# A change to a kernel

A Trainium2 kernel in Tile for eight cores. Each change is traced through the code before it is run; then its result is given, and at the end why.

## The inputs

From the reference program:

~~~python
D_MODEL = 2048
BATCH = 1
SEQ = 256
DEPTH = 1
CHUNK = 64
EPS = 1e-6
M_HEADS = 8
M_QK_DIM = 128
M_V_DIM = D_MODEL // M_HEADS
M_CONV = 4
M_QK = M_HEADS * M_QK_DIM
M_V = M_HEADS * M_V_DIM
A_HEADS = 32
A_KV_HEADS = 4
A_HEAD_DIM = D_MODEL // A_HEADS
A_Q = A_HEADS * A_HEAD_DIM
A_KV = A_KV_HEADS * A_HEAD_DIM
WINDOW = 128
WINDOW_CHUNKS = WINDOW // CHUNK
P_HEADS = 8
P_KEYS = 128
P_EXPERTS = P_KEYS * P_KEYS
P_TOPK = 16
P_QDIM = 256
P_HALF = P_QDIM // 2
P_TOKEN_BLOCK = 128
IN_SPLITS = (M_QK, M_QK, M_V, M_V, M_HEADS, M_HEADS, A_Q, A_KV, A_KV, D_MODEL, D_MODEL)
N_IN = M_QK * 2 + M_V * 2 + M_HEADS * 2 + A_Q + A_KV * 2 + D_MODEL * 2
kernel_name = "hybrid_mlstm_swa_sink_peer_block"
_drawn_inputs = setup_float32
def setup_float32(seed: int = 0) -> dict:
    key = jax.random.key(0)
    ks = jax.random.split(key, 20)
    f32 = jnp.float32
    L = DEPTH
    def nrm(k, shape, scale):
        return jax.random.normal(k, shape, f32) * scale
    return {
        'x': jax.random.normal(ks[0], (BATCH, SEQ, D_MODEL), f32),
        'norm1_w': 1.0 + nrm(ks[1], (L, D_MODEL), 0.02),
        'w_in': nrm(ks[2], (L, D_MODEL, N_IN), D_MODEL ** -0.5),
        'conv_w': nrm(ks[3], (L, M_CONV, 2 * M_QK), M_CONV ** -0.5),
        'b_igate': nrm(ks[4], (L, M_HEADS), 0.1),
        'b_fgate': 3.0 + 3.0 * jax.random.uniform(ks[5], (L, M_HEADS), f32),
        'mlstm_norm_w': 1.0 + nrm(ks[6], (L, M_V_DIM), 0.02),
        'q_norm_w': 1.0 + nrm(ks[7], (L, A_HEAD_DIM), 0.02),
        'k_norm_w': 1.0 + nrm(ks[8], (L, A_HEAD_DIM), 0.02),
        'sinks': nrm(ks[9], (L, A_HEADS), 0.5),
        'w_proj_m': nrm(ks[10], (L, M_V, D_MODEL), M_V ** -0.5),
        'w_proj_a': nrm(ks[11], (L, A_Q, D_MODEL), A_Q ** -0.5),
        'w_out': nrm(ks[12], (L, D_MODEL, D_MODEL), D_MODEL ** -0.5),
        'norm2_w': 1.0 + nrm(ks[13], (L, D_MODEL), 0.02),
        'w_peer_q': nrm(ks[14], (L, D_MODEL, P_HEADS * P_QDIM), D_MODEL ** -0.5),
        'sub_keys': nrm(ks[15], (L, 2, P_KEYS, P_HALF), P_HALF ** -0.5),
        'expert_u': nrm(ks[16], (L, P_EXPERTS, D_MODEL), D_MODEL ** -0.5),
        'expert_v': nrm(ks[17], (L, P_EXPERTS, D_MODEL), P_HEADS ** -0.5),
    }
def setup_float32(seed=0):
    import zlib
    import numpy as np
    out = dict(_drawn_inputs(seed))
    spreads = {}
    factors = {'b_igate': 64.0,
     'mlstm_norm_w': 10.242,
     'q_norm_w': 8.0,
     'k_norm_w': 7.537,
     'sinks': 8.0,
     'norm2_w': 8.895}
    for name, (base, spread) in spreads.items():
        noise = np.random.default_rng([zlib.crc32(name.encode()), seed]).standard_normal(out[name].shape)
        drawn = base * np.exp(spread * noise) if base else spread * noise
        out[name] = __import__('jax').numpy.asarray(drawn.astype(out[name].dtype))
    for name, factor in factors.items():
        out[name] = (out[name] * factor).astype(out[name].dtype)
    return out
def setup_inputs():
    return {k: jnp.asarray(v).astype(jnp.bfloat16) for k, v in setup_float32(0).items()}
~~~

## The kernel

This version passes the check below.

~~~python
from contextlib import ExitStack
from concourse import mybir
import concourse.bass as bass
ACT = mybir.ActivationFunctionType
ALU = mybir.AluOpType
AX = mybir.AxisListType
BF = mybir.dt.bfloat16
HF = mybir.dt.float16
F32 = mybir.dt.float32
U16 = mybir.dt.uint16
GROUPS = [list(range(8))]
EPS = 1e-6
KB = 1024
def input_shard_spec():
    ax = ("core_a", "core_b", "hbm")
    return {
        "expert_u": (None, ax, None),
        "expert_v": (None, ax, None),
        "w_proj_m": (None, None, ax),
        "w_proj_a": (None, None, ax),
        "w_peer_q": (None, None, ax),
        "sinks": (None, ax),
        "b_igate": (None, ax),
        "b_fgate": (None, ax),
    }
def kernel(tc, ins, outs):
    nc = tc.nc
    V, A, PE, PL, SP = nc.vector, nc.scalar, nc.tensor, nc.gpsimd, nc.sync
    out = outs[0]
    es = ExitStack()
    big = es.enter_context(tc.sbuf_pool(name="big", bufs=1))
    cst = es.enter_context(tc.sbuf_pool(name="cst", bufs=1))
    ptr = es.enter_context(tc.psum_pool(name="ptr", bufs=2))
    pmm = es.enter_context(tc.psum_pool(name="pmm", bufs=6))
    def at(shape, dt, kb, name):
        return big.tile(shape, dt, name=name, offset=int(kb * KB))
    cur = {"scr": 35 * KB}
    def scr(shape, dt, name, zone="scr"):
        n = 1
        for d in shape[1:]:
            n *= d
        n *= 4 if dt == F32 else 2
        n = (n + 31) // 32 * 32
        o = cur[zone]
        cur[zone] = o + n
        return big.tile(shape, dt, name=name, offset=o)
    def mm(name="mm", shape=(128, 512), dt=F32):
        return pmm.tile(list(shape), dt, name=name, tag="mm")
    def trt(shape, name="tr", dt=HF):
        return ptr.tile(list(shape), dt, name=name, tag="tr")
    ET = mybir.EngineType
    SYNC = mybir.DependencyInfo(mybir.DependencyClass.Sync, mybir.DependencyReason.DATA)
    def after(inst, dep):
        tc.add_manual_dep(getattr(inst, "ins", inst), getattr(dep, "ins", dep).name, SYNC, reason="load order")
        return inst
    pid = nc.partition_id()
    es.enter_context(tc.manual_schedule(engines={ET.PE, ET.Activation, ET.DVE, ET.SP, ET.Pool}))
    uT = [at([128, 8, 4, 32, 2], BF, 4 * j, f"uT{j}") for j in range(16)]
    us = {}
    wqk = at([128, 16, 256], BF, 64, "wqk")
    wvm = at([128, 16, 256], BF, 72, "wvm")
    wom = at([128, 16, 256], BF, 80, "wom")
    wqa = at([128, 16, 256], BF, 88, "wqa")
    wkv = at([128, 16, 128], BF, 96, "wkv")
    wif = at([128, 16, 16], BF, 100, "wif")
    wg = [at([128, 16, 256], BF, 100.5, "wgm"), at([128, 16, 256], BF, 108.5, "wga")]
    xt = at([128, 2, 2048], BF, 128, "xt")
    xnT = at([128, 16, 256], HF, 136, "xnT")
    hall = [at([128, 8, 512], HF, 144, "hmall"), at([128, 8, 512], HF, 152, "haall")]
    wpj = [at([128, 16, 256], BF, 160, "wpm"), at([128, 16, 256], BF, 168.5, "wpa")]
    xown = cst.tile([128, 2, 256], BF, name="xown")
    xh = xt[:].bitcast(HF)
    ident = cst.tile([128, 128], BF, name="ident")
    idh = cst.tile([128, 128], HF, name="idh")
    identf = cst.tile([128, 128], F32, name="identf")
    onesf = cst.tile([128, 128], F32, name="onesf")
    tri = scr([128, 128], F32, "tri")
    mbig = scr([128, 128], BF, "mbig")
    io2 = cst.tile([128, 128, 2], HF, name="io2")
    io16 = cst.tile([128, 16], HF, name="io16")
    epst = cst.tile([128, 1], F32, name="epst")
    stg = scr([16, 128], BF, "stg")
    stgb = scr([16, 128], BF, "stgb")
    smol = cst.tile([128, 6], BF, name="smol")
    skn = scr([128, 2, 128], BF, "skn")
    zer = scr([128, 128], BF, "zer")
    V.memset(ident[:], 0.0)
    V.memset(zer[:], 0.0)
    V.memset(stgb[:], 0.0)
    V.memset(epst[:], EPS)
    V.memset(onesf[:], 1.0)
    V.memset(mbig[:], 0.0)
    xin = ins["x"][0].rearrange("(b p) d -> p b d", p=128)
    win = ins["w_in"][0].rearrange("(k p) c -> p k c", p=128)
    kp = lambda ap: ap.rearrange("(k p) c -> p k c", p=128)
    uin = ins["expert_u"][0].rearrange("(j p) d -> p j d", p=128)
    vin = ins["expert_v"][0].rearrange("(j p) d -> p j d", p=128)
    def uload(j):
        us[j] = at([128, 8, 512], BF, 117 if j % 2 == 0 else 184.5, f"us{j}")
        src = ins["expert_u"][0][256 * j:256 * j + 256, :].rearrange("(g y) (a d) -> a y g d", y=32, a=4)
        return [SP.dma_start(out=us[j][32 * a:32 * a + 32, :, :], in_=src[a]) for a in range(4)]
    def ut(j):
        for h in range(2):
            V.transpose(out=uT[2 * j + h][:].rearrange("p b g y m -> p g b (y m)").bitcast(F32),
                        in_=us[j][:, 4 * h:4 * h + 4, :].bitcast(F32).rearrange("p g (b x) -> p g b x", x=32))
    SP.dma_start(out=xt[:, 0, :], in_=xin[:, 0, :])
    SP.dma_start(out=xt[:, 1, :], in_=xin[:, 1, :])
    A.preload_act_table_set("natural_log_exp_and_others")
    A.dma_start(out=stg[:], in_=ins["norm1_w"][0].rearrange("(k p) -> k p", p=128))
    A.dma_start(out=stgb[4:12, :], in_=ins["conv_w"][0].rearrange("j (a c) -> j a c", a=2)[:, :, bass.ds(pid * 128, 128)])
    A.dma_start(out=stgb[12:13, 0:64], in_=ins["q_norm_w"][0:1, :])
    A.dma_start(out=stgb[13:14, 0:64], in_=ins["k_norm_w"][0:1, :])
    PL.affine_select(out=ident[:], in_=ident[:], pattern=[[-1, 128]], compare_op=ALU.not_equal, fill=1.0, base=0, channel_multiplier=1)
    PL.dma_start(out=smol[:, 0:1], in_=ins["b_igate"][0].partition_broadcast(128))
    PL.dma_start(out=smol[:, 1:2], in_=ins["b_fgate"][0].partition_broadcast(128))
    PL.dma_start(out=smol[:, 2:6], in_=ins["sinks"][0].partition_broadcast(128))
    n2row = scr([1, 256], BF, "n2row")
    PL.dma_start(out=n2row[:].rearrange("o (a c) -> o a c", a=4), in_=ins["norm2_w"].rearrange("o (a r c) -> o a r c", a=4, r=8)[:, :, bass.ds(pid, 1), :].rearrange("o a r c -> o a (r c)"))
    PL.dma_start(out=stgb[2:4, :], in_=ins["mlstm_norm_w"][0].rearrange("(k p) -> k p", p=128))
    SP.dma_start(out=wif[:], in_=win[:, :, 6144:6160])
    SP.dma_start(out=wqa[:], in_=win[:, :, bass.ds(pid * 256 + 6160, 256)])
    kvh = pid // 2
    SP.dma_start(out=wkv[:, :, 0:64], in_=win[:, :, bass.ds(kvh * 64 + 8208, 64)])
    SP.dma_start(out=wkv[:, :, 64:128], in_=win[:, :, bass.ds(kvh * 64 + 8464, 64)])
    SP.dma_start(out=wqk[:, :, 0:128], in_=win[:, :, bass.ds(pid * 128, 128)])
    SP.dma_start(out=wqk[:, :, 128:256], in_=win[:, :, bass.ds(pid * 128 + 1024, 128)])
    SP.dma_start(out=wvm[:], in_=win[:, :, bass.ds(pid * 256 + 2048, 256)])
    SP.dma_start(out=wom[:], in_=win[:, :, bass.ds(pid * 256 + 4096, 256)])
    SP.dma_start(out=wg[1][:], in_=win[:, :, bass.ds(pid * 256 + 10768, 256)])
    SP.dma_start(out=wg[0][:], in_=win[:, :, bass.ds(pid * 256 + 8720, 256)])
    SP.dma_start(out=skn[:], in_=ins["sub_keys"][0].rearrange("c k h -> k c h"))
    for b in range(2):
        SP.dma_start(out=xown[:, b, :].rearrange("p (a c) -> p a c", a=4), in_=xin[:, b, :].rearrange("p (a r c) -> p a r c", a=4, r=8)[:, :, bass.ds(pid, 1), :].rearrange("p a r c -> p a (r c)"))
    uload(0)
    SP.dma_start(out=wpj[1][:], in_=kp(ins["w_proj_a"][0]))
    SP.dma_start(out=wpj[0][:], in_=kp(ins["w_proj_m"][0]))
    PL.affine_select(out=tri[:], in_=onesf[:], pattern=[[1, 128]], compare_op=ALU.is_ge, fill=0.0, base=0, channel_multiplier=-1)
    PL.affine_select(out=mbig[:], in_=mbig[:], pattern=[[1, 128]], compare_op=ALU.is_ge, fill=1e30, base=0, channel_multiplier=-1)
    PL.iota(io2[:], pattern=[[1, 128], [0, 2]], base=0, channel_multiplier=0, allow_small_or_imprecise_dtypes=True)
    PL.iota(io16[:], pattern=[[1, 16]], base=0, channel_multiplier=0, allow_small_or_imprecise_dtypes=True)
    dmy = cst.tile([128, 8], F32, name="dmy")
    ss = cst.tile([128, 2, 2], F32, name="ss")
    sst = cst.tile([128, 2], F32, name="sst")
    lg = cst.tile([128, 2], F32, name="lg")
    rs1 = cst.tile([128, 2], F32, name="rs1")
    jnk = at([128, 1024], BF, 178.5, "jnk")
    jnk2 = at([128, 1024], BF, 60, "jnk2")
    V.tensor_copy(idh[:], ident[:])
    jnk3 = at([128, 1024], BF, 62, "jnk3")
    for b in range(2):
        A.activation(jnk[:], xt[:, b, 0:1024], ACT.Square, accum_out=ss[:, b, 0:1])
        V.scalar_tensor_tensor(out=(jnk2, jnk3)[b][:], in0=xt[:, b, 1024:2048], scalar=1.0, in1=xt[:, b, 1024:2048], op0=ALU.mult, op1=ALU.mult, accum_out=ss[:, b, 1:2])
        V.tensor_tensor(out=sst[:, b:b + 1], in0=ss[:, b, 0:1], in1=ss[:, b, 1:2], op=ALU.add)
        A.activation(lg[:, b:b + 1], sst[:, b:b + 1], ACT.Ln, scale=1.0 / 2048, bias=epst[:])
        A.activation(rs1[:, b:b + 1], lg[:, b:b + 1], ACT.Exp, scale=-0.5)
    for b in range(2):
        V.tensor_scalar(out=xh[:, b, :], in0=xt[:, b, :], scalar1=rs1[:, b:b + 1], scalar2=None, op0=ALU.mult)
    wu = mm("wu")
    NW = 44
    for i in range(NW):
        PE.matmul(wu[:, 0:128], lhsT=ident[:], rhs=(ident if i == 0 else zer)[:], start=(i == 0), stop=(i == NW - 1))
    vt = trt([128, 16], "vt", BF)
    PE.transpose(vt[:], stg[:], ident[0:16, 0:16])
    vec = cst.tile([128, 32], F32, name="vec")
    V.tensor_copy(vec[:, 0:16], vt[:])
    for q in range(8):
        t = trt([128, 2, 256], "xtr")
        for kk in range(2):
            k = 2 * q + kk
            for b in range(2):
                PE.transpose(t[:, kk, b * 128:b * 128 + 128], xh[:, b, k * 128:k * 128 + 128], idh[:])
        for kk in range(2):
            k = 2 * q + kk
            if q not in (1, 3, 6):
                V.tensor_scalar(out=xnT[:, k, :], in0=t[:, kk, :], scalar1=vec[:, k:k + 1], scalar2=None, op0=ALU.mult)
            else:
                A.mul(xnT[:, k, :], t[:, kk, :], vec[:, k:k + 1])
    V.tensor_copy(identf[:], wu[:, 0:128])
    io1 = cst.tile([128, 16, 2], HF, name="io1")
    V.tensor_copy(io1[:], io2[:, bass.ds(pid * 16, 16), :])
    def nat(o, w, lo=0, n=128):
        for k in range(16):
            PE.matmul(o, lhsT=xnT[:, k, lo:lo + n], rhs=w[:, k, :], start=(k == 0), stop=(k == 15))
    def trn(o, w, c0):
        for k in range(16):
            PE.matmul(o, lhsT=w[:, k, c0:c0 + 128], rhs=xnT[:, k, :], start=(k == 0), stop=(k == 15))
    class Exchange:
        def __init__(self, *dsts):
            self.dsts = dsts
            self.cm = tc.collective(replica_groups=GROUPS, shared_outs=list(dsts), sems=len(dsts))
            self.cc = self.cm.__enter__()
            self.mark = PL.memset(dmy[:], 0.0)
            self.n = 0
        def send(self, src, pat="R p f -> S p R f", a2a=False):
            i = self.n
            self.n += 1
            r = self.cc.sems[i]
            kw = {"rearrange": pat} if a2a else {"repeat": pat}
            inc = self.cc.remote_dma_broadcast_einops(self.dsts[i], src, remote_sem=r, **kw)
            self.cc.wait_inc(r, inc, acquire=[self.dsts[i]])
            if self.n == len(self.dsts):
                self.cm.__exit__(None, None, None)
    gp = mm("gp")
    for b in range(2):
        nat(gp[:, b * 16:b * 16 + 16], wif, b * 128)
    gt = cst.tile([128, 2, 2], F32, name="gt")
    for j in range(2):
        V.tensor_scalar(out=gt[:, j, :], in0=gp[:, 0:32].rearrange("p (b c) -> p b c", b=2)[:, :, bass.ds(pid + 8 * j, 1)].rearrange("p b c -> p (b c)"),
                        scalar1=smol[:, j:j + 1], scalar2=None, op0=ALU.add)
    fab = cst.tile([128, 2], F32, name="fab")
    V.scalar_tensor_tensor(out=fab[:], in0=gt[:, 1, :], scalar=-1.0, in1=gt[:, 1, :], op0=ALU.mult, op1=ALU.max)
    A.activation(fab[:], fab[:], ACT.Exp, scale=-1.0)
    A.activation(fab[:], fab[:], ACT.Ln, bias=1.0)
    lf = cst.tile([128, 2], F32, name="lf")
    V.scalar_tensor_tensor(out=lf[:], in0=gt[:, 1, :], scalar=0.0, in1=fab[:], op0=ALU.min, op1=ALU.subtract)
    qp = mm("qp")
    for b in range(2):
        nat(qp[:, b * 256:b * 256 + 256], wqa, b * 128)
    sq = scr([128, 512], F32, "sq")
    A.activation(sq[:], qp[:], ACT.Square)
    n10 = cst.tile([128, 10], F32, name="n10")
    V.tensor_reduce(out=n10[:, 0:8], in_=sq[:].rearrange("p (a d) -> p a d", d=64), axis=AX.X, op=ALU.add)
    Fp = mm("Fp")
    PE.matmul(Fp[:, 0:1], lhsT=tri[:], rhs=lf[:, 0:1], start=True, stop=True)
    PE.matmul(Fp[:, 1:2], lhsT=onesf[:], rhs=lf[:, 0:1], start=True, stop=False)
    PE.matmul(Fp[:, 1:2], lhsT=tri[:], rhs=lf[:, 1:2], start=False, stop=True)
    Fs = cst.tile([128, 2], F32, name="Fs")
    V.tensor_copy(Fs[:], Fp[:, 0:2])
    av = cst.tile([128, 2], F32, name="av")
    V.tensor_tensor(out=av[:], in0=gt[:, 0, :], in1=Fs[:], op=ALU.subtract)
    kv = mm("kv")
    for b in range(2):
        nat(kv[:, b * 128:b * 128 + 128], wkv, b * 128)
    nat(kv[:, 256:320], wkv[:, :, 64:128], 64)
    ar = mm("ar")
    for b in range(2):
        PE.transpose(ar[0:1, b * 128:b * 128 + 128], av[:, b:b + 1], identf[:])
    vt2 = trt([128, 16], "vt2", BF)
    PE.transpose(vt2[:], stgb[:], ident[0:16, 0:16])
    V.tensor_copy(vec[:, 16:32], vt2[:])
    n2p = trt([128, 2, 2], "n2p", BF)
    for m in range(2):
        PE.transpose(n2p[:, m, 0:1], n2row[:].rearrange("o (q m) -> o m q", m=2)[:, m, :], ident[0:1, 0:1])
    V.tensor_copy(vec[:, 16:18], n2p[:, :, 0])
    kqs = cst.tile([64, 1], F32, name="kqs")
    V.scalar_tensor_tensor(out=kqs[:], in0=vec[0:64, 28:29], scalar=0.125, in1=vec[0:64, 29:30], op0=ALU.mult, op1=ALU.mult)
    mln = cst.tile([128, 2], F32, name="mln")
    V.tensor_scalar(out=mln[:], in0=vec[:, 18:20], scalar1=0.5, scalar2=None, op0=ALU.mult)
    cdg = at([128, 8, 128], BF, 176.5, "cdg")
    for j in range(8):
        V.tensor_scalar(out=cdg[:, j, :], in0=ident[:], scalar1=vec[:, 20 + 2 * (j % 4) + j // 4:21 + 2 * (j % 4) + j // 4], scalar2=None, op0=ALU.mult)
    j4 = scr([128, 64], BF, "j4")
    for b in range(2):
        A.activation(j4[:], kv[:, b * 128:b * 128 + 64], ACT.Square, accum_out=n10[:, 8 + b:9 + b])
    A.activation(n10[:], n10[:], ACT.Ln, scale=1.0 / 64, bias=epst[:])
    A.activation(n10[:], n10[:], ACT.Exp, scale=-0.5)
    arow = scr([1, 256], F32, "arow")
    V.tensor_copy(arow[:], ar[0:1, 0:256])
    mrow = scr([1, 256], F32, "mrow")
    V.tensor_tensor_scan(out=mrow[:], data0=arow[:], data1=arow[:], initial=0.0, op0=ALU.max, op1=ALU.max)
    kn = scr([128, 2, 64], HF, "kn")
    for b in range(2):
        V.tensor_scalar(out=kn[:, b, :], in0=kv[:, b * 128:b * 128 + 64], scalar1=n10[:, 8 + b:9 + b], scalar2=None, op0=ALU.mult)
    qn = scr([128, 8, 64], HF, "qn")
    V.tensor_tensor(out=qn[:], in0=qp[:].rearrange("p (a d) -> p a d", d=64), in1=n10[:, 0:8].unsqueeze(2).to_broadcast([128, 8, 64]), op=ALU.mult)
    vd = scr([128, 3, 2, 64], HF, "vd")
    for j, c0 in ((0, 64), (1, 256), (2, 192)):
        A.copy(vd[:, j, :, :], kv[:, c0:c0 + 64].unsqueeze(1).to_broadcast([128, 2, 64]))
    qk = mm("qk")
    trn(qk[:, 0:256], wqk, 0)
    Mb = mm("Mb")
    PE.matmul(Mb[:, 0:128], lhsT=onesf[0:1, :], rhs=mrow[:, 0:128], start=True, stop=False)
    PE.matmul(Mb[:, 0:128], lhsT=ident[:], rhs=mbig[:], start=False, stop=True)
    PE.matmul(Mb[:, 128:256], lhsT=onesf[0:1, :], rhs=mrow[:, 128:256], start=True, stop=True)
    PE.matmul(Mb[:, 256:384], lhsT=onesf[0:1, :], rhs=mrow[:, 128:256], start=True, stop=False)
    PE.matmul(Mb[:, 256:384], lhsT=ident[:], rhs=mbig[:], start=False, stop=True)
    for b in range(2):
        PE.matmul(Mb[:, 384 + b:385 + b], lhsT=mrow[:, b * 128:b * 128 + 128], rhs=onesf[0:1, 0:1], start=True, stop=True)
    kt = trt([64, 256], "kt")
    for b in range(2):
        PE.transpose(kt[:, b * 128:b * 128 + 128], kn[:, b, :], idh[:])
    kTa = scr([64, 256], HF, "kTa")
    V.tensor_scalar(out=kTa[:], in0=kt[:], scalar1=kqs[:], scalar2=None, op0=ALU.mult)
    qt = trt([64, 4, 256], "qt")
    for h in range(4):
        for b in range(2):
            PE.transpose(qt[:, h, b * 128:b * 128 + 128], qn[:, b * 4 + h, :], idh[:])
    qTa = scr([64, 4, 256], HF, "qTa")
    V.tensor_copy(qTa[:], qt[:])
    flo = cst.tile([128, 2], F32, name="flo")
    V.scalar_tensor_tensor(out=flo[:], in0=Mb[:, 384:386], scalar=-1.0, in1=Fs[:], op0=ALU.mult, op1=ALU.subtract)
    V.tensor_scalar(out=flo[:], in0=flo[:], scalar1=20.0, scalar2=None, op0=ALU.min)
    A.activation(flo[:], flo[:], ACT.Exp)
    DT = scr([128, 384], F32, "DT")
    A.activation(DT[:, 0:256], Mb[:, 0:256], ACT.Exp, scale=-1.0, bias=av[:, 0:1])
    A.activation(DT[:, 256:384], Mb[:, 256:384], ACT.Exp, scale=-1.0, bias=av[:, 1:2])
    trn(qk[:, 256:512], wqk, 128)
    cin = scr([128, 2, 259], HF, "cin")
    V.memset(cin[:, :, 0:3], 0.0)
    V.tensor_copy(cin[:, :, 3:259], qk[:].rearrange("p (a t) -> p a t", a=2))
    pes = []
    for b in range(2):
        Lp = mm("Lp")
        L = Lp[:].rearrange("p (h s) -> p h s", h=4)
        for h in range(4):
            if b == 0:
                PE.matmul(L[:, h, :], lhsT=qTa[:, h, 0:128], rhs=kTa[:, 0:128], start=True, stop=True)
            else:
                PE.matmul(L[0:64, h, :], lhsT=qTa[:, h, 128:192], rhs=kTa[:, 64:192], start=True, stop=True)
                PE.matmul(L[64:128, h, :], lhsT=qTa[:, h, 192:256], rhs=kTa[:, 128:256], start=True, stop=True)
        if b == 0:
            V.memset(L[0:64, :, 64:128], -1e30)
        mx = scr([128, 4], F32, f"mx{b}")
        V.tensor_reduce(out=mx[:], in_=L, axis=AX.X, op=ALU.max)
        V.tensor_tensor(out=mx[:], in0=mx[:], in1=smol[:, 2:6], op=ALU.max)
        se = scr([128, 4], F32, f"se{b}")
        V.tensor_tensor(out=se[:], in0=smol[:, 2:6], in1=mx[:], op=ALU.subtract)
        V.tensor_scalar(out=mx[:], in0=mx[:], scalar1=-1.0, scalar2=None, op0=ALU.mult)
        pe = scr([128, 4, 128], HF, f"pe{b}")
        zz = scr([128, 4], F32, f"zz{b}")
        for h in range(4):
            A.activation(pe[:, h, :], L[:, h, :], ACT.Exp, bias=mx[:, h:h + 1], accum_out=zz[:, h:h + 1])
        A.activation(se[:], se[:], ACT.Exp)
        pes.append((pe, zz, se))
    vau = scr([128, 2, 257], HF, "vau")
    V.memset(vau[:, :, 256:257], 1.0)
    vp = mm("vp")
    nat(vp[:, 0:256], wvm, 0)
    cv = mm("cv")
    for a in range(2):
        for j in range(4):
            PE.matmul(cv[:, a * 256:a * 256 + 256], lhsT=cdg[:, 4 * a + j, :], rhs=cin[:, a, j:j + 256], start=(j == 0), stop=(j == 3))
    th = scr([128, 512], F32, "th")
    A.activation(th[:], cv[:], ACT.Tanh, scale=0.5)
    for b in range(2):
        pe, zz, se = pes[b]
        V.tensor_tensor(out=zz[:], in0=zz[:], in1=se[:], op=ALU.add)
        V.reciprocal(zz[:], zz[:])
        for h in range(4):
            V.tensor_scalar(out=pe[:, h, :], in0=pe[:, h, :], scalar1=zz[:, h:h + 1], scalar2=None, op0=ALU.mult)
    qkT = scr([128, 512], HF, "qkT")
    V.scalar_tensor_tensor(out=qkT[:], in0=th[:], scalar=1.0, in1=cv[:], op0=ALU.add, op1=ALU.mult)
    nat(vp[:, 256:512], wvm, 128)
    hT = [scr([128, 512], HF, "hmT"), scr([128, 512], HF, "haT")]
    pTs = []
    for b in range(2):
        pe = pes[b][0]
        pt = trt([128, 4, 128], "pt")
        for h in range(4):
            PE.transpose(pt[:, h, :], pe[:, h, :], idh[:])
        pT = scr([128, 4, 128], HF, f"pT{b}")
        V.tensor_copy(pT[:], pt[:])
        pTs.append(pT)
    A.copy(vau[:, :, 0:256], vp[:].rearrange("p (b c) -> p b c", b=2))
    op_ = mm("op")
    nat(op_[:, 0:256], wom, 0)
    for b in range(2):
        pT = pTs[b]
        Op = mm("Op")
        O = Op[:].rearrange("p (h t) -> p h t", h=4)
        if b == 0:
            PE.matmul(Op[:], lhsT=vd[:, 0, :, :], rhs=pT[:], start=True, stop=True)
        else:
            PE.matmul(O[:, :, 0:64], lhsT=vd[:, 1, :, :], rhs=pT[:, :, 0:64], start=True, stop=True)
            PE.matmul(O[:, :, 64:128], lhsT=vd[:, 2, :, :], rhs=pT[:, :, 64:128], start=True, stop=True)
        for e in range(2):
            eng = V.tensor_copy if e else A.copy
            eng(hT[1][e * 64:e * 64 + 64, :].rearrange("p (j t) -> p j t", j=2)[:, :, b * 128:b * 128 + 128],
                Op[e * 64:e * 64 + 64, :].rearrange("p (j e t) -> p j e t", j=2, e=2)[:, :, e, :])
    x_ha = Exchange(hall[1][:])
    x_ha.send(hT[1][:])
    x_hm = Exchange(hall[0][:])
    Sp = mm("Sp")
    PE.matmul(Sp[:, 0:256], lhsT=qkT[:, 256:384], rhs=qkT[:, 0:256], start=True, stop=True)
    PE.matmul(Sp[:, 256:384], lhsT=qkT[:, 384:512], rhs=qkT[:, 128:256], start=True, stop=True)
    PT = scr([128, 384], HF, "PT")
    V.scalar_tensor_tensor(out=PT[:], in0=Sp[:, 0:384], scalar=0.25 * 128 ** -0.5, in1=DT[:], op0=ALU.mult, op1=ALU.mult)
    nat(op_[:, 256:512], wom, 128)
    so = scr([128, 512], F32, "so")
    A.activation(so[:], op_[:], ACT.Tanh, scale=0.5)
    V.tensor_scalar(out=so[:], in0=so[:], scalar1=1.0, scalar2=None, op0=ALU.add)
    hn = scr([128, 512], HF, "hn")
    st4 = cst.tile([128, 2, 4], F32, name="st4")
    nps = []
    for b in range(2):
        np_ = mm("np_")
        nps.append(np_)
        PE.matmul(np_[:, 0:257], lhsT=PT[:, b * 128:b * 128 + 128], rhs=vau[:, 0, :], start=True, stop=(b == 0))
        if b == 1:
            PE.matmul(np_[:, 0:257], lhsT=PT[:, 256:384], rhs=vau[:, 1, :], start=False, stop=True)
        j3 = scr([128, 256], BF, f"j3{b}")
        A.activation(j3[:], np_[:, 0:256], ACT.Square, scale=1.0 / 16, accum_out=st4[:, b, 0:1])
        V.tensor_copy(st4[:, b, 1:2], np_[:, 256:257])
    V.scalar_tensor_tensor(out=st4[:, :, 1:2], in0=st4[:, :, 1:2], scalar=-1.0, in1=st4[:, :, 1:2], op0=ALU.mult, op1=ALU.max)
    V.tensor_tensor(out=st4[:, :, 1:2], in0=st4[:, :, 1:2], in1=flo[:].unsqueeze(2), op=ALU.max)
    V.scalar_tensor_tensor(out=st4[:, :, 2:3], in0=st4[:, :, 1:2], scalar=EPS, in1=st4[:, :, 1:2], op0=ALU.mult, op1=ALU.mult)
    V.scalar_tensor_tensor(out=st4[:, :, 2:3], in0=st4[:, :, 2:3], scalar=1e-18, in1=st4[:, :, 0:1], op0=ALU.max, op1=ALU.add)
    A.preload_act_table_set("natural_log_exp_and_others")
    A.activation(st4[:, :, 3:4], st4[:, :, 2:3], ACT.Ln)
    A.activation(st4[:, :, 3:4], st4[:, :, 3:4], ACT.Exp, scale=-0.5)
    for b in range(2):
        V.scalar_tensor_tensor(out=hn[:, b * 256:b * 256 + 256], in0=nps[b][:, 0:256], scalar=st4[:, b, 3:4], in1=so[:, b * 256:b * 256 + 256], op0=ALU.mult, op1=ALU.mult)
    sg = [None, None]
    def gate(z, mid=None):
        gg = mm("gg")
        trn(gg[:, 0:256], wg[z], 0)
        if mid:
            mid()
        trn(gg[:, 256:512], wg[z], 128)
        s = at([128, 512], F32, 176.5 + 2 * z, f"sg{z}")
        A.activation(s[:], gg[:], ACT.Tanh, scale=0.5)
        V.tensor_scalar(out=s[:], in0=s[:], scalar1=1.0, scalar2=0.5, op0=ALU.add, op1=ALU.mult)
        sg[z] = s
    def mid():
        ht = trt([128, 2, 256], "ht")
        for j in range(2):
            for b in range(2):
                PE.transpose(ht[:, j, b * 128:b * 128 + 128], hn[:, b * 256 + j * 128:b * 256 + j * 128 + 128], idh[:])
        for j in range(2):
            V.tensor_scalar(out=hT[0][:, j * 256:j * 256 + 256], in0=ht[:, j, :], scalar1=mln[:, j:j + 1], scalar2=None, op0=ALU.mult)
    gate(1)
    mid()
    x_hm.send(hT[0][:])
    yall = [at([128, 8, 256], HF, 128 + 4 * m, f"yall{m}") for m in range(2)]
    x_y = Exchange(yall[0][:], yall[1][:])
    gate(0)
    skT = cst.tile([128, 2, 128], F32, name="skT")
    st_ = trt([128, 2, 128], "st_", BF)
    for c in range(2):
        PE.transpose(st_[:, c, :], skn[:, c, :], ident[:])
    V.tensor_copy(skT[:], st_[:])
    wo = at([128, 16, 256], BF, 64, "wo")
    wpq = at([128, 16, 256], BF, 72, "wpq")
    def woload(a):
        return SP.dma_start(out=wo[:, :, 64 * a:64 * a + 64], in_=kp(ins["w_out"][0])[:, :, bass.ds(pid * 64 + 512 * a, 64)])
    def wpqload(a):
        src = ins["w_peer_q"][0].rearrange("(a r x m) c -> a x r (m c)", a=4, r=8, m=2)
        return SP.dma_start(out=wpq[32 * a:32 * a + 32, :, :].rearrange("x (r m) c -> x r (m c)", m=2), in_=src[a])
    after(woload(0), x_hm.mark)
    woload(1)
    after(woload(2), x_y.mark)
    woload(3)
    for a in range(4):
        wpqload(a)
    ut(0)
    yT = [cst.tile([128, 256], HF, name=f"yT{m}") for m in range(2)]
    yb = [at([128, 512], F32, 180.5, "yb0"), at([128, 512], F32, 182.5, "yb1")]
    for z in (1, 0):
        for m in range(2):
            zp = mm("zp", (128, 256))
            c = slice(m * 256, m * 256 + 256)
            for k in range(16):
                PE.matmul(zp[:], lhsT=wpj[z][:, k, m * 128:m * 128 + 128],
                          rhs=hall[z][:, k // 2, (k % 2) * 256:(k % 2) * 256 + 256], start=(k == 0), stop=(k == 15))
            V.tensor_tensor(out=yb[z][:, c], in0=zp[:], in1=sg[z][:, c], op=ALU.mult)
            if z == 0:
                V.tensor_tensor(out=yT[m][:], in0=yb[0][:, c], in1=yb[1][:, c], op=ALU.add)
                x_y.send(yT[m][:])
    xall = [at([128, 8, 256], BF, 160 + 4 * m, f"xall{m}") for m in range(2)]
    ssr = cst.tile([128, 8, 2], F32, name="ssr")
    x_x = Exchange(xall[0][:], xall[1][:], ssr[:])
    vt_ = [None] * 16
    for j in range(4, 16):
        vt_[j] = at([128, 2048], BF, 64 + 4 * j, f"v{j}")
    VORD = list(range(4, 16)) + list(range(4))
    def vload(j):
        return SP.dma_start(out=vt_[j][:], in_=vin[:, j, :])
    msg = [cst.tile([128, 256], BF, name=f"msg{m}") for m in range(2)]
    sso = cst.tile([128, 2], F32, name="sso")
    x2s = at([128, 512], F32, 168.5, "x2s")
    x2b = at([128, 512], BF, 172.5, "x2b")
    xps = [mm("xp", (128, 256)) for m in range(2)]
    for j in range(2):
        for m in range(2):
            xp = xps[m]
            if j == 0:
                for b in range(2):
                    PE.matmul(xp[:, b * 128:b * 128 + 128], lhsT=xown[:, b, :].rearrange("p (q m) -> p m q", m=2)[:, m, :], rhs=ident[:], start=(b == 0), stop=False)
            for r in range(8):
                PE.matmul(xp[:], lhsT=wo[:, 2 * r + j, :].rearrange("p (q m) -> p m q", m=2)[:, m, :], rhs=yall[j][:, r, :], start=False, stop=(j == 1 and r == 7))
    sp2 = mm("sp2")
    for m in range(2):
        c = slice(m * 256, m * 256 + 256)
        V.tensor_scalar(out=msg[m][:], in0=xps[m][:], scalar1=vec[:, 16 + m:17 + m], scalar2=None, op0=ALU.mult)
        A.activation(x2s[:, c], xps[m][:], ACT.Square)
        x_x.send(msg[m][:])
    for b in range(2):
        for m in range(2):
            PE.matmul(sp2[:, b:b + 1], lhsT=x2s[:, m * 256 + b * 128:m * 256 + b * 128 + 128], rhs=onesf[:, 0:1], start=(m == 0), stop=(m == 1))
    V.tensor_copy(sso[:], sp2[:, 0:2])
    x_x.send(sso[:])
    iall = [cst.tile([128, 8, 48], HF, name=f"iall{b}") for b in range(2)]
    x_i = [Exchange(iall[0][:])]
    hist = [x_i[0].mark] * 3
    def metered(f, j):
        d = f(j)
        d = d if isinstance(d, list) else [d]
        after(d[0], hist[-3])
        hist.append(d[-1])
    for j in range(1, 8):
        metered(uload, j)
    for m in range(2):
        A.copy(x2b[:, m * 256:m * 256 + 256], xps[m][:])
    x2r = cst.tile([128, 2, 256], BF, name="x2r")
    xrt = trt([128, 2, 256], "xrt", BF)
    for m in range(2):
        for b in range(2):
            PE.transpose(xrt[:, b, m * 128:m * 128 + 128], x2b[:, m * 256 + b * 128:m * 256 + b * 128 + 128], ident[:])
    A.copy(x2r[:].rearrange("p b (q m) -> p b m q", m=2), xrt[:].rearrange("p b (m q) -> p b m q", m=2))
    A.preload_act_table_set("natural_log_exp_and_others")
    ssx = cst.tile([128, 2], F32, name="ssx")
    V.tensor_reduce(out=ssx[:], in_=ssr[:].rearrange("p r b -> p b r"), axis=AX.X, op=ALU.add)
    rs2 = cst.tile([128, 2], F32, name="rs2")
    A.activation(rs2[:], ssx[:], ACT.Ln, scale=1.0 / 2048, bias=epst[:])
    A.activation(rs2[:], rs2[:], ACT.Exp, scale=-0.5)
    dgs = []
    for b in range(2):
        dg = at([128, 128], F32, 173.5 + 0.5 * b, f"dg{b}")
        V.tensor_scalar(out=dg[:], in0=identf[:], scalar1=rs2[:, b:b + 1], scalar2=None, op0=ALU.mult)
        dgs.append(dg)
    qqs = [mm("qq", (128, 256)) for m in range(2)]
    for j in range(2):
        for m in range(2):
            for r in range(8):
                PE.matmul(qqs[m][:], lhsT=wpq[:, 2 * r + j, m * 128:m * 128 + 128], rhs=xall[j][:, r, :], start=(j == 0 and r == 0), stop=(j == 1 and r == 7))
    qf = at([128, 512], F32, 170.5, "qf")
    for m in range(2):
        A.copy(qf[:, m * 256:m * 256 + 256], qqs[m][:])
    rp = mm("rp")
    for b in range(2):
        PE.matmul(rp[:, b * 128:b * 128 + 128], lhsT=onesf[:], rhs=dgs[b][:], start=True, stop=True)
    rb = cst.tile([128, 256], BF, name="rb")
    V.tensor_copy(rb[:], rp[:, 0:256])
    ut(1)
    xs = at([128, 16, 256], HF, 136, "xs")
    for j in range(2):
        for q in range(2):
            V.tensor_tensor(out=xs[:].rearrange("p (r j) t -> p j r t", j=2)[:, j, 4 * q:4 * q + 4, :], in0=xall[j][:, 4 * q:4 * q + 4, :],
                            in1=rb[:].unsqueeze(1).to_broadcast([128, 4, 256]), op=ALU.mult)
    sc = mm("sc")
    for b in range(2):
        for c in range(2):
            PE.matmul(sc[:, b * 256 + c * 128:b * 256 + c * 128 + 128], lhsT=qf[:, c * 256 + b * 128:c * 256 + b * 128 + 128], rhs=skT[:, c, :], start=True, stop=True)
    for j in range(4):
        vt_[j] = at([128, 2048], BF, 64 + 4 * j, f"v{j}")
    rcv = {(0, 0): cst.tile([128, 8, 64], BF, name="rcv00")}
    x_r = []
    for j in VORD:
        metered(vload, j)
    v16 = cst.tile([128, 2, 2, 16], F32, name="v16")
    i16 = cst.tile([128, 2, 2, 16], U16, name="i16")
    l16 = cst.tile([128, 2, 2, 16], HF, name="l16")
    bst = cst.tile([128, 2, 16], F32, name="bst")
    pos = cst.tile([128, 2, 16], U16, name="pos")
    pab = cst.tile([128, 2, 2, 16], U16, name="pab")
    pabf = cst.tile([128, 2, 2, 16], HF, name="pabf")
    msg2 = [cst.tile([128, 3, 16], HF, name=f"msg2{b}") for b in range(2)]
    def topk(b):
        s = [sc[:, b * 256 + c * 128:b * 256 + c * 128 + 128] for c in range(2)]
        s2 = [at([128, 128], F32, 128 + 0.5 * (2 * b + c), f"s2_{b}{c}") for c in range(2)]
        for c in range(2):
            V.max(v16[:, b, c, 0:8], s[c])
        for c in range(2):
            V.match_replace(s2[c][:], v16[:, b, c, 0:8], s[c], -1e30)
        for c in range(2):
            V.max(v16[:, b, c, 8:16], s2[c][:])
        cd = at([128, 16, 16], F32, 130 + b, f"cd{b}")
        V.tensor_tensor(out=cd[:], in0=v16[:, b, 0, :].unsqueeze(2).to_broadcast([128, 16, 16]), in1=v16[:, b, 1, :].unsqueeze(1).to_broadcast([128, 16, 16]), op=ALU.add)
        cdf = cd[:].rearrange("p a b -> p (a b)")
        V.max_index(i16[:, b, 0, 0:8], v16[:, b, 0, 0:8], s[0])
        V.max(bst[:, b, 0:8], cdf)
        V.max_index(i16[:, b, 1, 0:8], v16[:, b, 1, 0:8], s[1])
        cd2 = at([128, 256], F32, 132 + b, f"cd2_{b}")
        V.match_replace(cd2[:], bst[:, b, 0:8], cdf, -1e30)
        V.max_index(i16[:, b, 0, 8:16], v16[:, b, 0, 8:16], s2[0][:])
        V.max(bst[:, b, 8:16], cd2[:])
        V.max_index(i16[:, b, 1, 8:16], v16[:, b, 1, 8:16], s2[1][:])
        V.max_index(pos[:, b, 0:8], bst[:, b, 0:8], cdf)
        V.max_index(pos[:, b, 8:16], bst[:, b, 8:16], cd2[:])
        V.tensor_copy(l16[:, b, :, :], i16[:, b, :, :])
        nm = cst.tile([128, 1], F32, name=f"nm{b}")
        V.scalar_tensor_tensor(out=nm[:], in0=bst[:, b, 0:1], scalar=-1.0, in1=rs2[:, b:b + 1], op0=ALU.mult, op1=ALU.mult)
        ge = cst.tile([128, 16], F32, name=f"ge{b}")
        gz = cst.tile([128, 1], F32, name=f"gz{b}")
        A.activation(ge[:], bst[:, b, :], ACT.Exp, scale=rs2[:, b:b + 1], bias=nm[:], accum_out=gz[:])
        A.preload_act_table_set("gelu_and_others")
        V.tensor_scalar(out=pab[:, b, 0, :], in0=pos[:, b, :], scalar1=4, scalar2=None, op0=ALU.logical_shift_right)
        V.tensor_scalar(out=pab[:, b, 1, :], in0=pos[:, b, :], scalar1=15, scalar2=None, op0=ALU.bitwise_and)
        V.tensor_copy(pabf[:, b, :, :], pab[:, b, :, :])
        eq = at([128, 2, 16, 16], HF, 134 + b, f"eq{b}")
        V.tensor_tensor(out=eq[:], in0=pabf[:, b, :, :].unsqueeze(3).to_broadcast([128, 2, 16, 16]),
                        in1=io16[:].unsqueeze(1).unsqueeze(1).to_broadcast([128, 2, 16, 16]), op=ALU.is_equal)
        V.tensor_tensor(out=eq[:], in0=eq[:], in1=l16[:, b, :, :].unsqueeze(2).to_broadcast([128, 2, 16, 16]), op=ALU.mult)
        with nc.allow_low_precision("integers below 128 are exact in float16"):
            V.tensor_reduce(out=msg2[b][:, 0:2, :], in_=eq[:], axis=AX.X, op=ALU.add)
        V.reciprocal(gz[:], gz[:])
        V.tensor_scalar(out=msg2[b][:, 2, :], in0=ge[:], scalar1=gz[:], scalar2=None, op0=ALU.mult)
        x_i[b].send(msg2[b][:].rearrange("p q k -> p (q k)"))
        if b == 0:
            x_i.append(Exchange(iall[1][:]))
        else:
            x_r.append(Exchange(rcv[0, 0][:]))
    GA = at([128, 16, 256], HF, 144, "GA")
    P = [at([128, 16, 128], HF, 152 + 4 * b, f"P{b}") for b in range(2)]
    Gs = [at([128, 16, 128], HF, 160 + 4 * b, f"Gs{b}") for b in range(2)]
    O1 = [at([128, 64, 16, 2], HF, 128 + 4 * b, f"O1_{b}") for b in range(2)]
    idx = [cst.tile([128, 3, 128], HF, name=f"idx{b}") for b in range(2)]
    pend = {}
    def upair(jp):
        up = mm("up")
        for jj in range(2):
            for k in range(16):
                PE.matmul(up[:, jj * 256:jj * 256 + 256], lhsT=uT[2 * jp + jj][:, k // 2, :, :, k % 2].rearrange("p g y -> p (g y)"), rhs=xs[:, k, :], start=(k == 0), stop=(k == 15))
        ups[jp] = up
    ups = {}
    def gelu(jp):
        up = ups[jp]
        A.activation(GA[:, 2 * jp:2 * jp + 2, :].rearrange("p a t -> p (a t)"), up[:], ACT.Gelu)
    def route(b):
        ir = cst.tile([128, 3, 8, 16], HF, name=f"ir{b}")
        A.copy(ir[:], iall[b][:].rearrange("p r (g k) -> p g r k", k=16))
        it = trt([128, 3, 128], "it")
        for q in range(3):
            PE.transpose(it[:, q, :], ir[:, q, :, :].rearrange("p r k -> p (r k)"), idh[:])
        A.copy(idx[b][:], it[:])
    def oneh1(b):
        V.tensor_tensor(out=O1[b][:], in0=idx[b][:, 0, :].rearrange("p (a b) -> p a b", b=2).unsqueeze(2).to_broadcast([128, 64, 16, 2]),
                        in1=io1[:].unsqueeze(1).to_broadcast([128, 64, 16, 2]), op=ALU.is_equal)
        V.tensor_tensor(out=O1[b][:], in0=O1[b][:], in1=idx[b][:, 2, :].rearrange("p (a b) -> p a b", b=2).unsqueeze(2).to_broadcast([128, 64, 16, 2]), op=ALU.mult)
    def onehot(g):
        b, t0 = g // 4, (g % 4) * 32
        O2 = at([128, 16, 128, 2], HF, 168.5 + 8 * (g % 3), f"O2_{g}")
        V.tensor_tensor(out=O2[:], in0=idx[b][:, 1, t0:t0 + 32].rearrange("p (a b) -> p a b", b=2).unsqueeze(2).to_broadcast([128, 16, 128, 2]),
                        in1=io2[:].unsqueeze(1).to_broadcast([128, 16, 128, 2]), op=ALU.is_equal)
        pend[g] = O2
    def gmat(g):
        b, t0 = g // 4, (g % 4) * 32
        Gp = mm("Gp")
        for t in range(32):
            PE.matmul(Gp[:, t * 16:t * 16 + 16], lhsT=pend[g][:, t // 2, :, t % 2], rhs=O1[b][:, (t0 + t) // 2, :, t % 2], start=True, stop=True)
        A.copy(Gs[b][:, :, t0:t0 + 32], Gp[:].rearrange("p (t i) -> p i t", i=16))
    def pmul(b, c):
        V.tensor_tensor(out=P[b][:, 4 * c:4 * c + 4, :], in0=Gs[b][:, 4 * c:4 * c + 4, :], in1=GA[:, 4 * c:4 * c + 4, b * 128:b * 128 + 128], op=ALU.mult)
    topk(0)
    for j in range(4):
        if j >= 2:
            ut(j)
        upair(j)
        gelu(j)
    route(0)
    ut(4)
    upair(4)
    ut(5)
    topk(1)
    gelu(4)
    for j in range(5, 8):
        if j > 5:
            ut(j)
        upair(j)
        gelu(j)
    oneh1(0)
    for g in range(4):
        onehot(g)
        gmat(g)
    route(1)
    for c in range(4):
        pmul(0, c)
    oneh1(1)
    for g in range(4, 8):
        onehot(g)
    fin = at([128, 2, 256], BF, 189.5, "fin")
    fall = at([128, 8, 256], BF, 136, "fall")
    oap = out[0].rearrange("(b p) (a r c) -> b a p r c", p=128, a=4, r=8)
    def vchunk(b, i, more=None):
        op2 = mm("op2")
        for n, e in enumerate(VORD):
            PE.matmul(op2[:], lhsT=P[b][:, e, :], rhs=vt_[e][:, i * 512:i * 512 + 512], start=(n == 0), stop=(n == 15))
        vout(b, i, op2, more)
    def vout(b, i, op2, more=None):
        ev = at([128, 8, 64], BF, 184.5 + (b * 4 + i) % 4, f"ev{b}{i}")
        A.copy(ev[:], op2[:].rearrange("p (s c) -> p s c", s=8))
        if (b, i) != (0, 0):
            rcv[b, i] = at([128, 8, 64], BF, 160 + 4 * b + i, f"rcv{b}{i}")
            x_r.append(Exchange(rcv[b, i][:], *([more[:]] if more else [])))
        x_r[-1].send(ev[:], "R p S f -> S p R f", True)
    def vall(b):
        ops = [mm("op2") for i in range(4)]
        for n, e in enumerate(VORD):
            for i in range(4):
                PE.matmul(ops[i][:], lhsT=P[b][:, e, :], rhs=vt_[e][:, i * 512:i * 512 + 512], start=(n == 0), stop=(n == 15))
            if n in (7, 9, 11, 13):
                gmat(4 + (n - 7) // 2)
        for i in range(4):
            vout(b, i, ops[i])
    def vsum(b, i):
        rc = rcv[b, i][:]
        fs = at([128, 64], F32, 188.5 + 0.25 * ((b * 4 + i) % 2), f"fs{b}{i}")
        V.tensor_reduce(out=fs[:], in_=rc.rearrange("p r c -> p c r"), axis=AX.X, op=ALU.add)
        V.tensor_tensor(out=fin[:, b, i * 64:i * 64 + 64], in0=fs[:], in1=x2r[:, b, i * 64:i * 64 + 64], op=ALU.add)
    def emit(b, c0, c1):
        f = at([128, 8, c1 - c0], BF, 140 + 4 * (c0 > 0), f"f{b}{c0}") if b else fall
        Exchange(f[:]).send(fin[:, b, c0:c1])
        for a in range(c0 // 64, c1 // 64):
            SP.dma_start(out=oap[b, a], in_=f[:, :, a * 64 - c0:a * 64 - c0 + 64])
    vall(0)
    for c in range(4):
        pmul(1, c)
    vchunk(1, 0)
    for i in range(4):
        vsum(0, i)
    emit(0, 0, 256)
    vchunk(1, 1)
    vsum(1, 0)
    vchunk(1, 2)
    vsum(1, 1)
    vsum(1, 2)
    emit(1, 0, 192)
    f3 = at([128, 8, 64], BF, 144, "f3")
    vchunk(1, 3, f3)
    vsum(1, 3)
    x_r[-1].send(fin[:, 1, 192:256])
    SP.dma_start(out=oap[1, 3], in_=f3[:])
    es.close()
~~~

## The check

Each version is built for the chip and then run in the instruction-level simulator with its race detector on. The run must end, and the outputs must be finite and agree with the reference within bounds. A version can fail by a data race, a semaphore race, a deadlock, NaN or inf, wrong values, a read of memory that it has not written, or a refusal by the build. The simulator fills memory that was never written with NaN and refuses most reads of bytes that still belong to an earlier tile. Tile gives a tile its slot at its first write; tiles of one tag take their slots in the order in which the code first writes them, while other ready work may be reordered; a deadlock over slots is found when the kernel is built.

## Change 1, to the kernel above

~~~diff
--- before.py
+++ after.py
@@ -460,10 +460,8 @@
     ssr = cst.tile([128, 8, 2], F32, name="ssr")
     x_x = Exchange(xall[0][:], xall[1][:], ssr[:])
     vt_ = [None] * 16
-    for j in range(4, 16):
+    def vload(j):
         vt_[j] = at([128, 2048], BF, 64 + 4 * j, f"v{j}")
-    VORD = list(range(4, 16)) + list(range(4))
-    def vload(j):
         return SP.dma_start(out=vt_[j][:], in_=vin[:, j, :])
     msg = [cst.tile([128, 256], BF, name=f"msg{m}") for m in range(2)]
     sso = cst.tile([128, 2], F32, name="sso")
@@ -497,7 +495,7 @@
         d = d if isinstance(d, list) else [d]
         after(d[0], hist[-3])
         hist.append(d[-1])
-    for j in range(1, 8):
+    for j in (1, 2):
         metered(uload, j)
     for m in range(2):
         A.copy(x2b[:, m * 256:m * 256 + 256], xps[m][:])
@@ -519,19 +517,19 @@
         V.tensor_scalar(out=dg[:], in0=identf[:], scalar1=rs2[:, b:b + 1], scalar2=None, op0=ALU.mult)
         dgs.append(dg)
     qqs = [mm("qq", (128, 256)) for m in range(2)]
+    rp = mm("rp")
+    rb = cst.tile([128, 256], BF, name="rb")
     for j in range(2):
         for m in range(2):
+            if (j, m) == (0, 1):
+                for b in range(2):
+                    PE.matmul(rp[:, b * 128:b * 128 + 128], lhsT=onesf[:], rhs=dgs[b][:], start=True, stop=True)
+                V.tensor_copy(rb[:], rp[:, 0:256])
             for r in range(8):
                 PE.matmul(qqs[m][:], lhsT=wpq[:, 2 * r + j, m * 128:m * 128 + 128], rhs=xall[j][:, r, :], start=(j == 0 and r == 0), stop=(j == 1 and r == 7))
     qf = at([128, 512], F32, 170.5, "qf")
     for m in range(2):
         A.copy(qf[:, m * 256:m * 256 + 256], qqs[m][:])
-    rp = mm("rp")
-    for b in range(2):
-        PE.matmul(rp[:, b * 128:b * 128 + 128], lhsT=onesf[:], rhs=dgs[b][:], start=True, stop=True)
-    rb = cst.tile([128, 256], BF, name="rb")
-    V.tensor_copy(rb[:], rp[:, 0:256])
-    ut(1)
     xs = at([128, 16, 256], HF, 136, "xs")
     for j in range(2):
         for q in range(2):
@@ -541,12 +539,10 @@
     for b in range(2):
         for c in range(2):
             PE.matmul(sc[:, b * 256 + c * 128:b * 256 + c * 128 + 128], lhsT=qf[:, c * 256 + b * 128:c * 256 + b * 128 + 128], rhs=skT[:, c, :], start=True, stop=True)
-    for j in range(4):
-        vt_[j] = at([128, 2048], BF, 64 + 4 * j, f"v{j}")
+    sc1 = at([128, 256], F32, 176.5, "sc1")
+    A.copy(sc1[:], sc[:, 256:512])
     rcv = {(0, 0): cst.tile([128, 8, 64], BF, name="rcv00")}
     x_r = []
-    for j in VORD:
-        metered(vload, j)
     v16 = cst.tile([128, 2, 2, 16], F32, name="v16")
     i16 = cst.tile([128, 2, 2, 16], U16, name="i16")
     l16 = cst.tile([128, 2, 2, 16], HF, name="l16")
@@ -556,7 +552,7 @@
     pabf = cst.tile([128, 2, 2, 16], HF, name="pabf")
     msg2 = [cst.tile([128, 3, 16], HF, name=f"msg2{b}") for b in range(2)]
     def topk(b):
-        s = [sc[:, b * 256 + c * 128:b * 256 + c * 128 + 128] for c in range(2)]
+        s = [(sc1 if b else sc)[:, c * 128:c * 128 + 128] for c in range(2)]
         s2 = [at([128, 128], F32, 128 + 0.5 * (2 * b + c), f"s2_{b}{c}") for c in range(2)]
         for c in range(2):
             V.max(v16[:, b, c, 0:8], s[c])
@@ -641,39 +637,49 @@
         A.copy(Gs[b][:, :, t0:t0 + 32], Gp[:].rearrange("p (t i) -> p i t", i=16))
     def pmul(b, c):
         V.tensor_tensor(out=P[b][:, 4 * c:4 * c + 4, :], in0=Gs[b][:, 4 * c:4 * c + 4, :], in1=GA[:, 4 * c:4 * c + 4, b * 128:b * 128 + 128], op=ALU.mult)
+    ut(1)
+    metered(uload, 3)
+    ut(2)
+    metered(uload, 4)
+    for j in range(4):
+        metered(vload, j)
+    upair(0)
+    upair(1)
     topk(0)
-    for j in range(4):
-        if j >= 2:
-            ut(j)
-        upair(j)
-        gelu(j)
+    gelu(0)
+    gelu(1)
+    upair(2)
+    gelu(2)
+    ut(3)
+    metered(uload, 5)
+    ut(4)
+    metered(uload, 6)
+    for j in range(4, 12):
+        metered(vload, j)
     route(0)
-    ut(4)
+    upair(3)
+    gelu(3)
     upair(4)
+    gelu(4)
+    oneh1(0)
+    onehot(0)
     ut(5)
-    topk(1)
-    gelu(4)
-    for j in range(5, 8):
-        if j > 5:
-            ut(j)
-        upair(j)
-        gelu(j)
-    oneh1(0)
-    for g in range(4):
+    gmat(0)
+    upair(5)
+    gelu(5)
+    for g in range(1, 4):
         onehot(g)
         gmat(g)
-    route(1)
-    for c in range(4):
+    metered(uload, 7)
+    metered(vload, 12)
+    for c in range(3):
         pmul(0, c)
-    oneh1(1)
-    for g in range(4, 8):
-        onehot(g)
     fin = at([128, 2, 256], BF, 189.5, "fin")
     fall = at([128, 8, 256], BF, 136, "fall")
     oap = out[0].rearrange("(b p) (a r c) -> b a p r c", p=128, a=4, r=8)
     def vchunk(b, i, more=None):
         op2 = mm("op2")
-        for n, e in enumerate(VORD):
+        for n, e in enumerate(range(16)):
             PE.matmul(op2[:], lhsT=P[b][:, e, :], rhs=vt_[e][:, i * 512:i * 512 + 512], start=(n == 0), stop=(n == 15))
         vout(b, i, op2, more)
     def vout(b, i, op2, more=None):
@@ -683,15 +689,10 @@
             rcv[b, i] = at([128, 8, 64], BF, 160 + 4 * b + i, f"rcv{b}{i}")
             x_r.append(Exchange(rcv[b, i][:], *([more[:]] if more else [])))
         x_r[-1].send(ev[:], "R p S f -> S p R f", True)
-    def vall(b):
-        ops = [mm("op2") for i in range(4)]
-        for n, e in enumerate(VORD):
-            for i in range(4):
-                PE.matmul(ops[i][:], lhsT=P[b][:, e, :], rhs=vt_[e][:, i * 512:i * 512 + 512], start=(n == 0), stop=(n == 15))
-            if n in (7, 9, 11, 13):
-                gmat(4 + (n - 7) // 2)
+    ops = []
+    def vpart(e):
         for i in range(4):
-            vout(b, i, ops[i])
+            PE.matmul(ops[i][:], lhsT=P[0][:, e, :], rhs=vt_[e][:, i * 512:i * 512 + 512], start=(e == 0), stop=(e == 15))
     def vsum(b, i):
         rc = rcv[b, i][:]
         fs = at([128, 64], F32, 188.5 + 0.25 * ((b * 4 + i) % 2), f"fs{b}{i}")
@@ -702,7 +703,33 @@
         Exchange(f[:]).send(fin[:, b, c0:c1])
         for a in range(c0 // 64, c1 // 64):
             SP.dma_start(out=oap[b, a], in_=f[:, :, a * 64 - c0:a * 64 - c0 + 64])
-    vall(0)
+    ops += [mm("op2") for i in range(4)]
+    for e in range(12):
+        vpart(e)
+    topk(1)
+    ut(6)
+    for j in range(13, 16):
+        metered(vload, j)
+    ut(7)
+    upair(6)
+    gelu(6)
+    route(1)
+    upair(7)
+    gelu(7)
+    oneh1(1)
+    onehot(4)
+    gmat(4)
+    pmul(0, 3)
+    onehot(5)
+    gmat(5)
+    for e in range(12, 16):
+        vpart(e)
+    for i in range(4):
+        vout(0, i, ops[i])
+    onehot(6)
+    gmat(6)
+    onehot(7)
+    gmat(7)
     for c in range(4):
         pmul(1, c)
     vchunk(1, 0)
~~~

### Trace

1. The hunks in order.
 - `vt_`: tiles are now created inside `vload`, and `VORD` is gone.
 - Early `uload` is cut from 1..7 to 1, 2.
 - `rp` matmuls and `rb` copy move between the `qq` groups (tag "mm"); `ut(1)` moves out.
 - New `sc1`, [128, 256] F32 at 176.5 KiB, is copied from `sc` by ScalarE; the bulk `vload` loop is removed.
 - `topk(1)` reads `sc1` instead of PSUM.
 - The main schedule is rewritten: `ut`, `uload`, `vload`, `upair`, `onehot`, `gmat` interleave, and `topk(1)` moves late.
 - `vchunk` order becomes 0..15; `vall` becomes `vpart(e)` over `ops`.
 - The tail has 12 `vpart`s, then `topk(1)`, the last two expert pairs, `gmat(4..7)` and the sends.

2. Names. `vchunk` and `vpart` read `vt_[e]` for e = 0..15. `vload` runs for 0..3, 4..11, 12, then 13..15. `vpart(0..11)` follows the loads of 0..11, and `vpart(12..15)` follows the rest. Every entry is a tile before its read, so no `None` is indexed.

3. PSUM, tag "mm", 6 slots. Around the moved `rp`, the first writes run qq0, rp, qq1. Earlier `xps` are freed by the `x2b` copies and `sp2` by the `sso` copy, all issued without needing `rp`. The `rp` matmuls wait for `dgs`, which come from `rs2` on ScalarE and DVE, before any `qq` read. The `rb` copy frees `rp`. No cycle forms here.

4. Later the four `ops` tiles stay held from `vpart(0)` to `vout`. Two slots remain. In that span come up6, up7, Gp4, Gp5, each drained by `gelu` or by `A.copy(Gs...)` before a third is required. On the ScalarE queue those drains appear in the same order as their producers. `sc` itself is freed by the `sc1` copy and `topk(0)`, and only up0 and up1 are written before `topk(0)`. Slots suffice.

5. The u and v staging. us even sits at 117 to 125 KiB, us odd at 184.5 to 192.5. `uload(3)` follows `ut(1)`, `uload(4)` follows `ut(2)`, 5 follows `ut(3)`, 6 follows `ut(4)`, 7 follows `ut(5)`. v13 (116 to 120), v14 and v15 overlay us6, and they are loaded after `ut(6)`. v0..v3 overlay `wo` and `wpq` (64 to 80), whose last reads are the `xp` and `qq` matmuls, already issued. `O2_2` (184.5) follows `ut(5)`; `uload(7)` is issued after `gmat(2)`, which reads it. These orders agree with the engine queues.

6. P and GA. `pmul(0, 0..2)` covers rows 0..11, needing `gelu(0..5)`, all issued before. `pmul(0, 3)` follows `gelu(6)` and `gelu(7)` and precedes `vpart(12)`. `Gs[0]` is complete after `gmat(3)`. Each row is written before it is read.

7. `topk(1)` scratch against `O1_0`. `O1_0` covers 128 to 132 KiB; `s2_10` lies at 129, `cd1` at 131. `topk(1)` now comes after `oneh1(0)`, but also after `gmat(3)`, the last reader of `O1_0`. DVE waits on PE work issued earlier. That ends.

8. Question: who else uses the bytes of `sc1`? It takes 256 × 4 = 1024 bytes, so 176.5 to 177.5 KiB. `cdg` and `sg0` lay there too; their last readers (the convolution matmuls and the `yb` products) are well before. Then `onehot` uses `O2 = at([128, 16, 128, 2], HF, 168.5 + 8 * (g % 3), ...)`, 16 × 128 × 2 × 2 = 8192 bytes:
 - g = 0: 168.5 to 176.5, ending exactly where `sc1` begins, so disjoint.
 - g = 1: 176.5 to 184.5, containing all of `sc1`.
 - g = 2: 184.5 to 192.5, disjoint.
 - g = 3: 168.5 again.

9. Where is `sc1` read? Through `s = [(sc1 if b else sc)[:, c * 128:c * 128 + 128] ...]` in `topk(1)`: `V.max`, `V.match_replace` and `V.max_index`, all on VectorE. In the new order `for g in range(1, 4): onehot(g); gmat(g)` is issued before `for e in range(12): vpart(e)` and `topk(1)`. So `V.tensor_tensor(out=O2[:], ...)` for g = 1 precedes on VectorE every read of `sc1`.

10. What does the first write of `O2_1` need? It gets its bytes at that write, and the earlier tile `sc1` must have been released, which depends on all of its accessors. The code before the change shows that later readers count: `uload(3)` was written ahead of `ut(1)` on the same 184.5 KiB bytes, and SP simply waited for VectorE. Here, however, the waiter and the reader share one engine. The kernel declares `tc.manual_schedule(engines={ET.PE, ET.Activation, ET.DVE, ET.SP, ET.Pool})`, so the VectorE stream follows the code and `topk(1)` cannot be pulled ahead. The Trainium skill's PSUM page likewise describes the VectorE queue as strict FIFO.

11. The cycle: `onehot(1)` waits for the release of `sc1`; the release waits for `topk(1)`; `topk(1)` stands behind `onehot(1)` on VectorE. Could another line break it? The `sc1` copy writes once and no copy of it is made elsewhere; `topk(0)` reads only `sc`. Before the change `topk(1)` preceded every `onehot` and read PSUM, so no such edge existed. Nothing closes it, and timing does not enter.

12. Remaining places. `route(1)` follows the `x_i[1]` send inside `topk(1)`. `oneh1(1)` at 132 to 136 follows `topk(1)`'s `cd2` and `eq`. `rcv01` at 161 overlays `Gs[0]`, last read by `pmul(0, 3)` before the sends. The reads of `sc1` as an F32 SBUF operand and ScalarE's copy from PSUM are legal. No second fault appears.

13. Weighing: the one fault is the overlap of `sc1` with `O2_1`, certain on every schedule that keeps the written VectorE order. Since slot waits are resolved when the kernel is built, the likely outcome is a deadlock found there, before any stale read of `sc1` could occur. A stale read would be the alternative only if the release ignored later readers, which step 10 speaks against.

Verdict before the run: it deadlocks (chance of passing: 4 in 100).

### Result

The version deadlocked.

~~~text
concourse.bass_interp.DeadlockException: Deadlock detected!
Tile O2_1_1481 (needed by I-1482, InstTensorTensor from kernel.py::629) is waiting for a slot of tag 'offset=180736 bytes=8192 bufs=1 align_bytes=32' of pool 'big' (bufs=1); live tiles on the bytes of that tag's free slots: sc1_1116.
If tiles on the same bytes must be live at the same time, give one of them other bytes, for example with offset= or a larger ring window.
Core 0, ins I-1484, InstMatmult from kernel.py::636 deadlocked waiting for instruction I-1482, InstTensorTensor from kernel.py::629 to complete in instruction I-1484
Core 0, ins I-1485, InstMatmult from kernel.py::636 deadlocked waiting for instruction I-1482, InstTensorTensor from kernel.py::629 to complete in instruction I-1485
Core 0, ins I-1485, InstMatmult from kernel.py::636 deadlocked waiting for instruction I-1484, InstMatmult from kernel.py::636 to start in instruction I-1485
Core 0, ins I-1486, InstMatmult from kernel.py::636 deadlocked waiting for instruction I-1485, InstMatmult from kernel.py::636 to start in instruction I-1486
Core 0, ins I-1487, InstMatmult from kernel.py::636 deadlocked waiting for instruction I-1486, I
~~~

## Why change 1 failed

Another version passed the same check. Against the failing version:

~~~diff
--- before.py
+++ after.py
@@ -539,7 +539,7 @@
     for b in range(2):
         for c in range(2):
             PE.matmul(sc[:, b * 256 + c * 128:b * 256 + c * 128 + 128], lhsT=qf[:, c * 256 + b * 128:c * 256 + b * 128 + 128], rhs=skT[:, c, :], start=True, stop=True)
-    sc1 = at([128, 256], F32, 176.5, "sc1")
+    sc1 = at([128, 256], F32, 125, "sc1")
     A.copy(sc1[:], sc[:, 256:512])
     rcv = {(0, 0): cst.tile([128, 8, 64], BF, name="rcv00")}
     x_r = []
~~~

`sc1 = at([128, 256], F32, 176.5, "sc1")` takes 1024 bytes per partition, 176.5 to 177.5 KiB. `onehot` places `O2` at `168.5 + 8 * (g % 3)`, 8192 bytes, so g = 1 takes 176.5 to 184.5 KiB and covers all of `sc1`. The message agrees: offset=180736 is 176.5 × 1024, bytes=8192, and the live tile is `sc1_1116`.

The changed order puts `onehot(1)` in the loop `for g in range(1, 4)`, ahead of `topk(1)`, the last reader of `sc1`. Both run on VectorE, whose order `tc.manual_schedule(...)` keeps as written. `O2_1` therefore waits for the release of `sc1`, and that release waits for `topk(1)`, which stands behind `O2_1` on the same engine. The matmuls of `gmat(1)` are the likely InstMatmult lines that follow in the message.

The deciding rule is that a tile takes its bytes at its first write, after the tiles living there are released. It comes from the task's statement and the message.

The repair's single line moves `sc1` to 125 KiB. The bytes 125 to 126 KiB lie between the even `us` tiles (117 to 125) and `xt` (128). v15, at 124 to 128, does overlap them, but `vload(15)` is issued after `topk(1)` and on SP, so it can wait. That cures the cycle.

On a chip. The build stops while the instructions are being ordered, so no program exists and nothing reaches a chip.

The trace in hindsight. The forecast was right. Steps 8 to 11 decided it: recounted, `sc1` spans 176.5 to 177.5 KiB inside `O2_1` at 176.5 to 184.5, and the VectorE order closes the cycle.

False steps: step 10 says "`uload(3)` was written ahead of `ut(1)`" before the change. There the loop `for j in range(1, 8)` did issue `uload(3)` before `ut(1)`, so that holds. Step 5 says us odd spans "184.5 to 192.5", 8192 bytes, which holds. Step 4 lists in the span "up6, up7, Gp4, Gp5", which matches the printed order.

The result settles the doubt in step 13: the build reported a deadlock rather than a stale read. Step 12's claim of no second fault is supported by the pass of the version differing in one line.

To carry over. When a change adds a tile at a fixed offset and moves its last reader later, list every tile whose bytes overlap it and check that none is first written, on the reader's own in-order engine, after the added tile's first write and before that last read.
